# A change to a kernel

A Trainium2 kernel in raw Bass for eight cores. Each change is traced through the code before it is run; then its result is given, and at the end why.

## The inputs

From the reference program:

~~~python
D_MODEL = 2048
BATCH = 1
SEQ = 512
DEPTH = 1
DEC_BATCH = 8
DEC_SEQ = 16
PAST_LEN = 1024
CHUNK = 64
HEAD_DIM = 128
H_FOX = 8
H_BAND = 8
W_FOX = H_FOX * HEAD_DIM
W_BAND = H_BAND * HEAD_DIM
LEFT_CHUNKS = 8
BAND_CHUNKS = LEFT_CHUNKS + 1
BAND_WINDOW = LEFT_CHUNKS * CHUNK
REL_MAX = 128
Q_BLOCK = 128
N_KEYS = 128
N_EXPERTS = N_KEYS * N_KEYS
PEER_HEADS = 8
PEER_TOPK = 16
PEER_QDIM = 256
PEER_HALF = PEER_QDIM // 2
PEER_BLOCK = 128
EPS = 1e-6
FORGET_BIAS = 3.0
ADA_SCALE = 0.5
C_IN = 3 * W_FOX + H_FOX + 3 * W_BAND + 2 * D_MODEL
kernel_name = 'fox_band_peer_adaln_streaming_step'
_drawn_inputs = setup_inputs
def setup_inputs(seed: int = 0) -> dict:
    key = jax.random.key(seed)
    ks = jax.random.split(key, 24)
    nrm = lambda k, shape, s: jax.random.normal(k, shape, jnp.float32) * s
    band_len = min(BAND_WINDOW, PAST_LEN)
    return {
        'x_prompt': nrm(ks[0], (BATCH, SEQ, D_MODEL), 1.0),
        'x_sample': nrm(ks[1], (DEC_BATCH, DEC_SEQ, D_MODEL), 1.0),
        'c_prompt': nrm(ks[2], (BATCH, D_MODEL), 1.0),
        'c_sample': nrm(ks[3], (DEC_BATCH, D_MODEL), 1.0),
        'cache_fox_k': nrm(ks[4], (DEPTH, DEC_BATCH, PAST_LEN, H_FOX, HEAD_DIM), 1.0),
        'cache_fox_v': nrm(ks[5], (DEPTH, DEC_BATCH, PAST_LEN, H_FOX, HEAD_DIM), 1.0),
        'cache_fox_logf': jax.nn.log_sigmoid(FORGET_BIAS + nrm(ks[6], (DEPTH, DEC_BATCH, PAST_LEN, H_FOX), 1.0)),
        'cache_band_k': nrm(ks[7], (DEPTH, DEC_BATCH, band_len, H_BAND, HEAD_DIM), 1.0),
        'cache_band_v': nrm(ks[8], (DEPTH, DEC_BATCH, band_len, H_BAND, HEAD_DIM), 1.0),
        'w_ada': nrm(ks[9], (DEPTH, D_MODEL, 6 * D_MODEL), ADA_SCALE * D_MODEL ** -0.5),
        'b_ada': nrm(ks[10], (DEPTH, 6 * D_MODEL), 0.01),
        'norm_mix': 1.0 + nrm(ks[11], (DEPTH, D_MODEL), 0.01),
        'norm_ffn': 1.0 + nrm(ks[12], (DEPTH, D_MODEL), 0.01),
        'w_in': nrm(ks[13], (DEPTH, D_MODEL, C_IN), D_MODEL ** -0.5),
        'b_forget': FORGET_BIAS + nrm(ks[14], (DEPTH, H_FOX), 0.5),
        'rel_bias': nrm(ks[15], (DEPTH, H_BAND, 2 * REL_MAX + 1), 0.5),
        'w_branch_fox': nrm(ks[16], (DEPTH, W_FOX, D_MODEL), W_FOX ** -0.5),
        'w_branch_band': nrm(ks[17], (DEPTH, W_BAND, D_MODEL), W_BAND ** -0.5),
        'w_out': nrm(ks[18], (DEPTH, D_MODEL, D_MODEL), D_MODEL ** -0.5),
        'w_query': nrm(ks[19], (DEPTH, D_MODEL, PEER_HEADS * PEER_QDIM), D_MODEL ** -0.5),
        'sub_keys': nrm(ks[20], (DEPTH, PEER_HEADS, 2, N_KEYS, PEER_HALF), PEER_HALF ** -0.5),
        'expert_u': nrm(ks[21], (DEPTH, N_EXPERTS, D_MODEL), D_MODEL ** -0.5),
        'expert_v': nrm(ks[22], (DEPTH, N_EXPERTS, D_MODEL), 1.0),
        'norm_final': 1.0 + nrm(ks[23], (D_MODEL,), 0.01),
    }
def setup_inputs(seed=0):
    import zlib
    import numpy as np
    out = dict(_drawn_inputs(seed))
    spreads = {}
    factors = {'cache_fox_logf': 13.344,
     'cache_band_k': 2.686,
     'norm_mix': 5.972,
     'norm_ffn': 11.108,
     'rel_bias': 2.801,
     'norm_final': 33.128}
    for name, (base, spread) in spreads.items():
        noise = np.random.default_rng([zlib.crc32(name.encode()), seed]).standard_normal(out[name].shape)
        drawn = base * np.exp(spread * noise) if base else spread * noise
        out[name] = __import__('jax').numpy.asarray(drawn.astype(out[name].dtype))
    for name, factor in factors.items():
        out[name] = (out[name] * factor).astype(out[name].dtype)
    return out
~~~

## The kernel

This version passes the check below. Parts that the changes do not touch are left out, as marked.

~~~python
from contextlib import ExitStack
import numpy as np
import concourse.bass as bass
from concourse import mybir
F32 = mybir.dt.float32
F32R = mybir.dt.float32r
U32 = mybir.dt.uint32
ALU = mybir.AluOpType
ACT = mybir.ActivationFunctionType
AX = mybir.AxisListType
P = 128
CORES = 8
D = 2048
DC = D // P
TP = 512
NB, TS = 8, 16
CH = TP // CORES
OWN = TS + CH
T = TS + TP
HALF = T // 2
H, HD = 8, 128
PAIRS = H // 2
PW = 2 * TS
PAST, BW = 1024, 512
REL = 128
QUAD = 32
WIDE = 512
NBLK = D // WIDE
QK_SCALE = HD ** -0.5
EPS = 1e-6
NEG = -1e30
LOWEST = -3e38
NKEY, TOPK = 128, 16
NEXP = NKEY * NKEY
ADA_BLOCKS = 6 * NBLK
ADA_FIRST = 2 * NBLK
ADA_LATE = ADA_BLOCKS - 2
ADA_ORDER = [half * NBLK + j for j in range(NBLK) for half in (1, 0)] + list(range(ADA_FIRST, ADA_BLOCKS))
CHUNKS = DC // NBLK
PARTS = 4
QUERIES = 4
TILE = 1024
KPT = TILE // WIDE
HEAD = 2 * P
HEAD_TILES = DC * HEAD // TILE
RAW, SPLIT = 8, 3
AHEAD = 3
RING = 6
GROUPS = 4
PER_GROUP = OWN // GROUPS
class Chip:
    def __init__(self, nc, ctx):
        self.nc, self.ctx = nc, ctx
        self.psum = ctx.enter_context(nc.psum_tensor("psum", [P, 8 * WIDE], F32))
        self.out_ready = self.sem("out_ready")
        self.out_read = self.sem("out_read")
        self.filled = 0
        self.emptied = 0
        self.products = 0
        self.full_at = []
    def sb(self, name, shape, dt=F32, ctx=None):
        return (ctx or self.ctx).enter_context(self.nc.sbuf_tensor(name, shape, dt))
    def sem(self, name):
        return self.nc.alloc_semaphore(name=name)
    def bank(self, b, n=1):
        return self.psum[:, b * WIDE:(b + n) * WIDE]
    def slot(self, u):
        return self.bank(2 * (u % 2)), self.bank(2 * (u % 2) + 1)
    def take_slot(self, pe):
        u = self.filled
        self.filled += 1
        if u >= 2:
            pe.wait_ge(self.out_read, u - 1)
        return self.slot(u)
    def count_fill(self):
        self.products += 1
        self.full_at.append((self.out_ready, self.products))
    def full_slot(self, dve):
        u = self.emptied
        self.emptied += 1
        dve.wait_ge(*self.full_at[u])
        return self.slot(u)
class WeightStream:
# ... lines 84 to 104 left out
    def open_splits(self, ctx):
        self.hi, self.lo = ([self.c.sb(f"weight_{half}{s}", [P, TILE], F32R, ctx) for s in range(SPLIT)] for half in ("hi", "lo"))
    def ready_splits(self, wholes, splits, extra, reach):
        until = splits
        while until < min(splits + extra, len(self.split_at)) and self.split_at[until] < wholes + splits + reach:
            until += 1
        return until
    def load(self, sp, until):
        while self.issued < min(until, len(self.plan)):
            n = self.issued
            if n >= RAW:
                before = n - RAW
                kind = self.plan[before][0]
                if kind == "whole":
                    sp.wait_ge(self.whole_used, self.count[before] + 1)
                else:
                    sp.wait_ge(self.divided[kind], self.cut[before] + 1)
            sp.dma_start(self.raw[:, n % RAW], self.plan[n][1]).then_inc(self.loaded[n % RAW], 16)
            self.issued += 1
    def round(self, act, until):
        while self.cut_hi < until:
            j = self.cut_hi
            n = self.split_at[j]
            self.cut_hi += 1
            act.wait_ge(self.loaded[n % RAW], 16 * (n // RAW + 1))
            if j >= SPLIT:
                act.wait_ge(self.split_used, j - SPLIT + 1)
            act.activation(self.hi[j % SPLIT][:], self.raw[:, n % RAW], ACT.Copy).then_inc(self.rounded, 1)
    def subtract(self, eng, who, until):
        while self.cut_lo[who] < until:
            j = self.cut_lo[who]
            n = self.split_at[j]
            self.cut_lo[who] += 1
            if self.plan[n][0] != who:
                continue
            eng.wait_ge(self.rounded, j + 1)
            eng.tensor_tensor(self.lo[j % SPLIT][:], self.raw[:, n % RAW], self.hi[j % SPLIT][:].bitcast(F32),
                              ALU.subtract).then_inc(self.divided[who], 1)
    def next_split(self, pe):
        j = self.used_split
        n = self.split_at[j]
        self.used_split += 1
        pe.wait_ge(self.divided[self.plan[n][0]], self.cut[n] + 1)
        return self.hi[j % SPLIT], self.lo[j % SPLIT]
    def next_whole(self, pe):
        n = self.whole_at[self.used_whole]
        self.used_whole += 1
        pe.wait_ge(self.loaded[n % RAW], 16 * (n // RAW + 1))
        return self.raw[:, n % RAW]
def load_consts(c, inp, names):
    k = {n: c.sb(f"const_{n}", list(inp[n].shape)) for n in names}
    at = 0
    for name, width in FIRST:
        k[name] = k["first"][:, at:at + width]
        at += width
    return k
class Ada:
    def __init__(self, c, ws, k):
        self.c, self.ws, self.k = c, ws, k
        self.cond_act = k["cond"]
        self.rows = [c.sb(f"ada_rows{b}", [P, WIDE]) for b in range(2)]
        self.features = c.sb("ada_features", [P, ADA_FIRST * 4, 2])
        self.staged = c.sb("ada_staged", [OWN, WIDE])
        self.dram = c.nc.dram_tensor("ada_tokens", [ADA_BLOCKS - ADA_FIRST, OWN, WIDE], F32, kind="Internal").ap()
        self.rows_ready, self.cond_ready = c.sem("ada_rows_ready"), c.sem("cond_ready")
        self.stored = c.sem("ada_stored")
    def multiply_tile(self, pe, n, i):
        bank = self.c.bank(4 + n % 2)
        if i == 0 and n >= 2:
            pe.wait_ge(self.rows_ready, n - 1)
        if i == 2 and n >= ADA_FIRST:
            m = n - ADA_FIRST
            pick = self.k["ident"][0:ADA_BLOCKS - ADA_FIRST, m:m + 1].broadcast_to([ADA_BLOCKS - ADA_FIRST, QUAD])
            pe.matmul(bank[0:QUAD, :], pick, self.k["b_late"][:], start=False, stop=False, skip_group_check=True)
        w = self.ws.next_whole(pe)
        for kk in range(KPT):
            chunk = i * KPT + kk
            q = (chunk + (n >= ADA_FIRST and chunk >= 4)) % 4
            mm = pe.matmul(bank[q * QUAD:(q + 1) * QUAD, :], self.cond_act[:, chunk, :], w[:, kk * WIDE:(kk + 1) * WIDE],
                           start=(chunk < 4), stop=(chunk >= DC - 4), skip_group_check=True)
        mm.then_inc(self.ws.whole_used, 1)
    def multiply(self, pe, n):
        for i in range(WIDE_TILES):
            self.multiply_tile(pe, n, i)
    def copy(self, dve, n):
        dve.wait_ge(self.ws.whole_used, self.last_tile[n] + 1)
        if n >= 2:
            dve.wait_ge(*self.c.full_at[self.turned_slot[n - 2]])
        dve.tensor_copy(self.rows[n % 2][:], self.c.bank(4 + n % 2)).then_inc(self.rows_ready, 1)
    def turn(self, pe, n):
        c = self.c
        a, _ = c.take_slot(pe)
        pe.wait_ge(self.rows_ready, n + 1)
        if n < ADA_FIRST:
            for f in range(4):
                mm = pe.matmul(a[:, f * 2:(f + 1) * 2], self.rows[n % 2][:, f * P:(f + 1) * P],
                               self.k["add_features"][:], start=True, stop=True)
        else:
            mm = pe.matmul(a[0:OWN, :], self.k["add_tokens"][:], self.rows[n % 2][:], start=True, stop=True)
        mm.then_inc(c.out_ready, 1)
        c.count_fill()
    def keep(self, dve, n):
        c = self.c
        self.turned_slot[n] = c.emptied
        a, _ = c.full_slot(dve)
        if n < ADA_FIRST:
            at = slice(4 * ADA_ORDER[n], 4 * ADA_ORDER[n] + 4)
            op = dve.tensor_tensor(self.features[:, at, :], a[:, 0:8].rearrange("p (f c) -> p f c", c=2),
                                   self.k["b_first"][:, at].unsqueeze(2).broadcast_to([P, 4, 2]), ALU.add)
        else:
            m = n - ADA_FIRST
            if n >= ADA_LATE:
                dve.tensor_copy(self.late[:, m * WIDE:(m + 1) * WIDE], a[0:OWN, :]).then_inc(c.out_read, 1)
                return
            if m:
                dve.wait_ge(self.stored, 16 * m)
            op = dve.tensor_copy(self.staged[:], a[0:OWN, :])
        op.then_inc(c.out_read, 1)
    def store(self, act, n, read):
        m = n - ADA_FIRST
        act.wait_ge(self.c.out_read, read)
        act.dma_start(self.dram[m], self.staged[:]).then_inc(self.stored, 16)
def wide_tile(ws, pe, out, x_hi, x_lo, i, tiles):
    w_hi, w_lo = ws.next_split(pe)
    for kk in range(KPT):
        chunk, at = i * KPT + kk, slice(kk * WIDE, (kk + 1) * WIDE)
        pe.matmul(out, x_hi(chunk), w_hi[:, at], start=(chunk == 0), stop=False, skip_group_check=True)
        pe.matmul(out, x_hi(chunk), w_lo[:, at], start=False, stop=False, skip_group_check=True)
        mm = pe.matmul(out, x_lo(chunk), w_hi[:, at], start=False, stop=(chunk == tiles * KPT - 1), skip_group_check=True)
    mm.then_inc(ws.split_used, 1)
def whole_product(ws, pe, out, x, tiles, second_half=None):
    for i in range(tiles):
        if second_half and i == tiles // 2:
            pe.wait_ge(*second_half)
        w = ws.next_whole(pe)
        for kk in range(KPT):
            chunk = i * KPT + kk
            mm = pe.matmul(out, x(chunk), w[:, kk * WIDE:(kk + 1) * WIDE], start=(chunk == 0),
                           stop=(chunk == tiles * KPT - 1), skip_group_check=True)
        mm.then_inc(ws.whole_used, 1)
    return ws.whole_used, ws.used_whole
def narrow_product(ws, pe, out, x_hi, x_lo):
    kt = TILE // P
    for i in range(DC // kt):
        w_hi, w_lo = ws.next_split(pe)
        for kk in range(kt):
            chunk, at = i * kt + kk, slice(kk * P, (kk + 1) * P)
            for j, (w, x) in enumerate(((w_hi, x_hi), (w_hi, x_lo), (w_lo, x_hi))):
                for h in range(2):
                    mm = pe.matmul(out[h][:, 0:HALF], w[:, at], x[:, chunk, h * HALF:(h + 1) * HALF],
                                   start=(chunk == 0 and j == 0), stop=(chunk == DC - 1 and j == 2))
        mm.then_inc(ws.split_used, 1)
    ws.c.full_at.append((ws.split_used, ws.used_split))
# ... lines 258 to 274 left out
WIDE_TILES = DC // KPT
# ... lines 276 to 290 left out
    ada = [(n, i) for n in range(ADA_FIRST, ADA_LATE) for i in range(WIDE_TILES)]
    wide = [(b, i) for b in range(QUERIES + 2 * NBLK) for i in range(WIDE_TILES)]
    turns, stores = [], []
    def some_ada(count):
        steps.extend(stores)
        stores.clear()
        for n in turns:
            steps.append(("ada_turn", n))
            stores.append(("ada_store", n))
        turns.clear()
        for n, i in ada[:count]:
            steps.append(("ada", n, i))
            if i == WIDE_TILES - 1:
                turns.append(n)
        del ada[:count]
    def some_wide(count):
        for b, i in wide[:count]:
            steps.append(("wide", b, i))
            if i == WIDE_TILES - 1:
                stores.append(("query_turn", b) if b < QUERIES else ("gate_store", b - QUERIES))
        del wide[:count]
# ... lines 312 to 319 left out
    for step in (("forget",), ("forget_turn",), ("forget_sum",), ("scores", 0), ("turn_v", 0), ("turn", 0), ("values", 0), ("pad", 0)):
        steps.append(step)
        if step[0] in ("forget", "forget_turn", "scores", "turn_v"):
# ... lines 323 to 344 left out
    for step in (("scores", last), ("turn_v", last), ("turn", last), ("s_scores", 1), ("values", last), ("s_vrows", 1),
                 ("s_turn", 1), ("s_values", 1), ("s_back", 1)):
# ... lines 347 to 351 left out
def tiles_of_step(step):
    return {"kv": 2, "ada": 1, "wide": 1, "part": 1}.get(
        step[0], (8, 4)[step[1]] if step[0] in ("s_scores", "s_values") else 0)
def earlier_splits(plan):
    moved, passed = [], []
    for tile in plan:
        at = len(moved)
        if tile[0] != "whole":
            while at and len(moved) - at < AHEAD and moved[at - 1][0] == "whole" and passed[at - 1] < SPLIT - 1:
                at -= 1
                passed[at] += 1
        moved.insert(at, tile)
        passed.insert(at, 0)
    return moved
# ... lines 366 to 369 left out
    for step in steps:
        n = tiles_of_step(step)
        if step[0] in ("ada", "s_scores", "s_values"):
# ... lines 373 to 380 left out
def mix_stage(c, inp, ws, ada, k, y_t, gate_rows, proj, logf_out):
# ... lines 382 to 384 left out
    with ExitStack() as tmp:
        sb = lambda name, shape, dt=F32: c.sb(name, shape, dt, tmp)
# ... lines 387 to 401 left out
        bias = cum[:, 2:4, :]
# ... lines 403 to 406 left out
        staged = sb("gate_staged", [OWN, WIDE])
# ... lines 408 to 433 left out
        bias_in = [c.sem(f"band_bias_in{b}") for b in range(2)]
        kv_stored = [c.sem(f"kv_stored{b}") for b in range(2)]
        L = [n + TS for n in past]
        emptied, u = {}, c.emptied + 1
        for step in steps:
# ... lines 439 to 445 left out
        with nc.Block() as block:
            @block.sync
            def _(sp):
                sp.dma_start(k["cond"][:], inp["cond"]).then_inc(cond_in, 16)
                for q in range(4):
                    sp.dma_start(x[:, 4 * q:4 * q + 4, :], inp["x_features"][:, 4 * q:4 * q + 4, :]).then_inc(x_in[q], 16)
                ws.load(sp, ws.mix_from + RAW)
            @block.gpsimd
            def _(pool):
                for step in steps:
                    if step[0] == "norm":
                        for i in range(step[1] * CHUNKS, (step[1] + 1) * CHUNKS, 2):
                            pool.wait_ge(hi, i + 1)
                            pool.tensor_tensor(xm_lo[:, i, :], value[:, i % 4, :], xm_hi[:, i, :].bitcast(F32),
                                               ALU.subtract).then_inc(lo_pool, 1)
                    elif step == ("part", NBLK - 1, PARTS - 1):
                        pool.wait_ge(lo_dve, DC // 2)
                        pool.wait_ge(lo_pool, DC // 2)
                        pool.wait_ge(forget_parts, NBLK)
                        pool.memset(q_pad, 0.0).then_inc(zeroed, 1)
                    ws.subtract(pool, "pool", limits[step][0])
            @block.tensor
            def _(pe):
# ... lines 469 to 472 left out
                for i in range(DC):
                    pe.wait_ge(squared["dve" if i % 2 else "act"], i // 2 + 1)
                    for h in range(2):
                        mm = pe.matmul(sums[h][:, 0:HALF], k["ones"][:], value[:, i % 4, h * HALF:(h + 1) * HALF],
# ... lines 477 to 480 left out
                for step in steps:
                    name = step[0]
                    if name == "part":
                        j, u = step[1], step[2]
                        if step[1:] == (NBLK - 1, 0):
                            pe.wait_ge(later_in, 16 * len(LATER))
                        if u == 0:
                            pe.wait_ge(lo_pool, (j + 1) * CHUNKS // 2)
# ... lines 489 to 595 left out
                    elif name == "s_scores":
# ... lines 597 to 600 left out
                        pe.wait_ge(exped, place[step])
                        pe.wait_ge(c.out_read, kv_slot[PAIRS - 1] if r == 0 else kv_slot[2 * PAIRS - 1])
                        q_flat = q_pad.rearrange("p h n -> p (h n)")
                        def stationary(h):
                            return q_flat[:, h * P + h // 2 * PW:h * P + (h // 2 + 1) * PW]
# ... lines 606 to 639 left out
                    elif name == "s_turn":
# ... lines 641 to 648 left out
                        a, _ = c.take_slot(pe)
                        pe.transpose(a[0:TS, 0:P], s_prob[:, past[r]:L[r]], k["ident"][:]).then_inc(c.out_ready, 1)
                        c.count_fill()
                        probs["s", r] = c.filled
# ... lines 653 to 676 left out
            def _(act):
# ... lines 678 to 693 left out
                for step in steps:
# ... lines 695 to 697 left out
                    if name == "norm":
                        act.wait_ge(mult_ready, step[1] + 1)
                        for i in range(step[1] * CHUNKS, (step[1] + 1) * CHUNKS):
# ... lines 701 to 706 left out
                            act.activation(value[:, i % 4, 0:TS], x[:, i, 0:TS], ACT.Identity, scale=mult[:, i, 1:2],
                                           bias=ada.features[:, i, 1:2]).then_inc(affine, 1)
                        ws.round(act, limits[step][0])
                    elif name == "forget_sum":
                        act.wait_ge(c.out_read, emptied[step])
                        for b in range(2):
                            act.dma_start(bias[:, b, :], inp["band_bias"][b]).then_inc(bias_in[b], 16)
                    elif name == "forget":
                        act.wait_ge(f_step, 4)
                        act.activation(ex, ex, ACT.Exp).then_inc(f_act, 1)
                        act.wait_ge(f_act, 1)
                        act.activation(lg, ex, ACT.Ln, bias=1.0).then_inc(f_act, 1)
                    elif name == "forget_turn":
                        act.wait_ge(f_step, 6)
# ... lines 721 to 725 left out
                    elif name == "scores":
                        i = place[step]
                        act.wait_ge(maxed, i + 1)
                        act.activation(prob[:], prob[:], ACT.Exp, scale=-1.0, bias=stat[:, 0:1], accum_out=stat[:, 1:2]).then_inc(exped, 1)
                        if step[1] == PAIRS - 1:
                            act.wait_ge(exped, i + 1)
                            act.dma_start(k["mask"][:], inp["band_mask"]).then_inc(mask_in, 16)
                        elif PAIRS <= step[1] < 2 * PAIRS - 2:
                            b = step[1] % 2
                            act.dma_start(bias[:, b, :], inp["band_bias"][step[1] - PAIRS + 2]).then_inc(bias_in[b], 16)
                        elif step[1] == 2 * PAIRS - 1:
                            act.dma_start(s_bias[:, 0:L[1]], inp["sample_bias"]).then_inc(s_bias_in, 16)
                    elif name == "gate_store":
                        act.wait_ge(wide_read, QUERIES + step[1] + 1)
                        act.dma_start(gate_rows[step[1]], staged[:]).then_inc(gate_stored, 16)
                    elif name == "ada_store":
                        ada.store(act, step[1], emptied["ada_turn", step[1]])
                    elif name == "s_scores":
                        i, r = place[step], step[1]
                        act.wait_ge(maxed, i + 1)
                        act.activation(s_prob[:, 0:L[r]], c.bank(4, 3)[:, 0:L[r]], ACT.Exp, bias=stat[:, 0:1],
                                       accum_out=stat[:, 1:2]).then_inc(exped, 1)
                for b in range(2):
                    act.wait_ge(kv_stored[b], 16 * PAIRS)
                act.wait_ge(gate_stored, 16 * 2 * NBLK)
                act.wait_ge(ada.stored, 16 * (ADA_LATE - ADA_FIRST))
                act.wait_ge(logf_stored, 16)
            @block.vector
            def _(dve):
                def read(op):
                    op.then_inc(c.out_read, 1)
                def softmax(i, scores, p_out, add=None):
                    dve.wait_ge(scored, i + 1)
                    if i:
                        dve.wait_ge(probed, i)
                    if add is None:
                        dve.tensor_reduce(stat[:, 0:1], scores, AX.X, ALU.max, negate=True).then_inc(maxed, 1)
                    else:
                        dve.tensor_tensor_reduce(out=p_out, in0=scores, in1=add, scale=-1.0, scalar=-LOWEST, op0=ALU.add,
                                                 op1=ALU.min, accum_out=stat[:, 0:1]).then_inc(maxed, 1)
                    dve.wait_ge(exped, i + 1)
                    dve.reciprocal(stat[:, 2:3], stat[:, 1:2]).then_inc(recip, 1)
                    dve.wait_ge(recip, i + 1)
                    dve.tensor_scalar(p_out, p_out, stat[:, 2:3], None, ALU.mult).then_inc(probed, 1)
                for i in range(1, DC, 2):
                    if i % 4 == 1:
# ... lines 772 to 786 left out
                for step in steps:
# ... lines 788 to 827 left out
                    elif name == "forget":
                        dve.wait_ge(later_in, 16 * len(LATER))
                        a, b = c.full_slot(dve)
                        dve.tensor_scalar(z[:, 0:HALF], a[0:H, 0:HALF], k["b_forget"][:], None, ALU.add)
                        dve.tensor_scalar(z[:, HALF:T], b[0:H, 0:HALF], k["b_forget"][:], None, ALU.add).then_inc(f_step, 1)
                        dve.wait_ge(f_step, 1)
                        dve.sem_inc(c.out_read, 1)
                        dve.tensor_scalar(mn, z[:], 0.0, None, ALU.min).then_inc(f_step, 1)
                        dve.tensor_scalar(ex, z[:], 0.0, None, ALU.max).then_inc(f_step, 1)
                        dve.wait_ge(f_step, 3)
                        dve.tensor_tensor(ex, mn, ex, ALU.subtract).then_inc(f_step, 1)
# ... lines 839 to 852 left out
                    elif name == "wide" and step[2] == WIDE_TILES - 1:
                        n, rows = step[1], c.bank(7)[0:OWN, :]
                        dve.wait_ge(ws.split_used, wide_full[n])
                        if n < QUERIES:
                            dve.tensor_scalar(q_rows[:, n % 2, :], rows, QK_SCALE, None, ALU.mult).then_inc(wide_read, 1)
                            continue
                        g = n - QUERIES
                        if g:
                            dve.wait_ge(gate_stored, 16 * g)
                        dve.tensor_copy(staged[:], rows).then_inc(wide_read, 1)
                    elif name == "query_turn":
                        n = step[1]
# ... lines 865 to 882 left out
                    elif name == "scores":
                        p = step[1]
                        add = k["mask"][:]
                        if p >= PAIRS:
                            add = bias[:, p % 2, :]
                            dve.wait_ge(bias_in[p % 2], 16 * ((p - PAIRS) // 2 + 1))
                            dve.wait_ge(mask_in, 16)
                            dve.tensor_tensor(add, add, k["mask"][:], ALU.add).then_inc(masked, 1)
                            dve.wait_ge(masked, p - PAIRS + 1)
                        elif p == 0:
                            dve.wait_ge(later_in, 16 * len(LATER))
                        softmax(place[step], c.bank(6), prob[:], add)
                    elif name == "turn_v":
# ... lines 896 to 937 left out
def final_stage(c, inp, ws, ada, k, y_t, gate_rows, x_own, idx_t, gate_t, x_norm, ada_rows, y_out):
    nc = c.nc
    with ExitStack() as tmp:
        sb = lambda name, shape, dt=F32: c.sb(name, shape, dt, tmp)
        rows = sb("expert_rows", [P, RING, D])
        x_hi, x_lo = (sb(f"token_{n}", [P, D], F32R) for n in ("hi", "lo"))
        pick = [sb(f"pick_token{b}", [P, P], F32R) for b in range(4)]
# ... lines 945 to 971 left out
        (cleared, x_split, picked, spread, dotted, zeroed, gelu, gated, widened, summed, copied, joined, added, done, square_done, root, stored) = (
            c.sem(f"expert_{n}") for n in ("cleared", "x_split", "picked", "spread", "dotted", "zeroed", "gelu", "gated", "widened", "summed",
                                            "copied", "joined", "added", "done", "square", "root", "stored"))
        small_in, keys_in, ada_in = c.sem("third_in"), c.sem("sub_keys_in"), c.sem("ada_in")
        gates_in = [c.sem(f"gates_in{r}") for r in range(2)]
        sem = {n: c.sem(f"third_{n}") for n in ("gated", "scaled", "x2", "squares", "root", "xn", "raised", "modulated", "shifted", "step", "exp", "found")}
# ... lines 978 to 981 left out
        def query_slot(eng, m, which):
            u = first_query + 2 * m + which
            eng.wait_ge(*c.full_at[u])
            return c.slot(u)[0]
        ada.late = ada_rows
        with nc.Block() as block:
            @block.sync
            def _(sp):
                branch, out = ws.mix_from + 2 * NBLK * H // KPT, ws.mix_from + 2 * NBLK * H // KPT + NBLK * WIDE_TILES
                for r in range(2):
                    sp.dma_start(sig[:, r, :].rearrange("t (n c) -> t n c", c=WIDE),
                                 gate_rows[r * NBLK:(r + 1) * NBLK].rearrange("n t c -> t n c")).then_inc(gates_in[r], 16)
                ws.load(sp, branch)
                early = ADA_LATE - ADA_FIRST
                for first, last in ((0, NBLK), (NBLK, early)):
                    sp.dma_start(ada_rows[:, first * WIDE:last * WIDE].rearrange("t (n c) -> t n c", c=WIDE),
                                 ada.dram[first:last].rearrange("n t c -> t n c")).then_inc(ada_in, 16)
                    if first == 0:
                        sp.dma_start(x_own[:], inp["x_own"]).then_inc(small_in, 16)
                        ws.load(sp, branch + RAW)
                sp.dma_start(gain, inp["norm_ffn"].broadcast_to([OWN, D])).then_inc(small_in, 16)
                ws.load(sp, out)
                sp.dma_start(keys, inp["sub_keys"]).then_inc(keys_in, 16)
                ws.load(sp, end)
                sp.wait_ge(ws.whole_used, len(ws.whole_at))
                sp.dma_start(last_gain, inp["norm_final"].broadcast_to([OWN, D])).then_inc(gain_in, 16)
                for i, half in enumerate((slice(0, D // 2), slice(D // 2, D))):
                    sp.wait_ge(done, 4 + i)
                    sp.dma_start(y_out[:, half], x_norm[:, half]).then_inc(stored, 16)
                sp.wait_ge(stored, 32)
            @block.tensor
            def _(pe):
                def turn_half(src, half):
                    slot = c.take_slot(pe)
                    for i in range(8):
                        mm = pe.transpose(slot[i // 4][:, (i % 4) * OWN:(i % 4 + 1) * OWN],
                                          src[:, (half * 8 + i) * P:(half * 8 + i + 1) * P], k["ident"][0:OWN, 0:OWN])
                    mm.then_inc(c.out_ready, 1)
                    c.count_fill()
                    return c.filled
                for g in range(NBLK):
                    fox_full.append(whole_product(ws, pe, c.bank(NBLK + g)[0:OWN, :], lambda i: y_t[:, 0, i, :], H // KPT))
# ... lines 1024 to 1043 left out
                def query_turn(m):
                    a, _ = c.take_slot(pe)
                    pe.wait_ge(query_in, m + 1)
                    for i in range(2):
                        mm = pe.transpose(a[:, i * OWN:(i + 1) * OWN], q_rows[:, m % 2, i * P:(i + 1) * P], k["ident"][0:OWN, 0:OWN])
                    mm.then_inc(c.out_ready, 1)
                    c.count_fill()
                def query_scores(m):
                    turned = c.filled
                    a, _ = c.take_slot(pe)
                    pe.wait_ge(c.out_read, turned)
                    for i in range(2):
                        mm = pe.matmul(a[0:OWN, i * P:(i + 1) * P], q_t[:, m % 2, i, :], keys[:, 2 * m + i, :], start=True, stop=True)
                    mm.then_inc(c.out_ready, 1)
                    c.count_fill()
# ... lines 1059 to 1080 left out
                a, _ = c.take_slot(pe)
                pe.transpose(a[:, 0:OWN], found[:, 0, :], k["ident"][0:OWN, 0:OWN]).then_inc(c.out_ready, 1)
                c.count_fill()
                pe.wait_ge(sem["found"], 2)
                a, _ = c.take_slot(pe)
                pe.transpose(a[:, 0:OWN], found[:, 2, :], k["ident"][0:OWN, 0:OWN]).then_inc(c.out_ready, 1)
                c.count_fill()
                for n in range(ADA_LATE, ADA_BLOCKS):
                    ada.turn(pe, n)
                pe.wait_ge(c.out_read, c.filled)
                pe.wait_ge(ada.rows_ready, ADA_BLOCKS)
                pe.wait_ge(x_split, 2)
                for t in range(OWN):
# ... lines 1094 to 1113 left out
                for n in range(NBLK):
                    pe.wait_ge(copied, n + 1)
                    pe.matmul(c.bank(4 + n)[0:OWN, :], k["ungroup"][:], sums[:, n * WIDE:(n + 1) * WIDE], start=True,
                              stop=True).then_inc(joined, 1)
            @block.scalar
            def _(act):
                for r in range(2):
                    act.wait_ge(gates_in[r], 16)
                    act.activation(sig[:, r, :], sig[:, r, :], ACT.Sigmoid).then_inc(sem["gated"], 1)
                act.activation(col[:, 3 + NBLK:4 + NBLK], k["ones"][0:OWN, 0:1], ACT.Sqrt)
                for n in range(NBLK):
                    act.wait_ge(sem["x2"], n + 1)
                    act.activation(sig[:, 1, n * WIDE:(n + 1) * WIDE], x_own[:, n * WIDE:(n + 1) * WIDE], ACT.Square,
                                   accum_out=col[:, 3 + n:4 + n]).then_inc(sem["squares"], 1)
                act.wait_ge(sem["xn"], 1)
                act.activation(col[:, 1:2], col[:, 1:2], ACT.Sqrt).then_inc(sem["root"], 1)
                act.wait_ge(cleared, 2)
                act.wait_ge(sem["modulated"], NBLK)
                act.activation(x_hi[0:OWN, :], x_norm[:], ACT.Copy).then_inc(x_split, 1)
                def exp_best(n):
                    act.wait_ge(sem["shifted"], n + 1)
                    act.activation(best[:, 2 * n:2 * n + 2], best[:, 2 * n:2 * n + 2], ACT.Exp).then_inc(sem["exp"], 1)
                for m in range(H):
                    act.wait_ge(*query_full[m])
                    act.activation(q_rows[:, m % 2, :], c.bank(6 + m % 2)[0:OWN, 0:HEAD], ACT.Copy).then_inc(query_in, 1)
                    a = query_slot(act, m, 0)
                    act.activation(q_t[:, m % 2], a[:, 0:2 * OWN].rearrange("p (i t) -> p i t", t=OWN),
                                   ACT.Copy).then_inc(c.out_read, 1)
                    a = query_slot(act, m, 1)
                    act.activation(score[:, 2 * m:2 * m + 2, :], a[0:OWN, 0:HEAD].rearrange("t (m k) -> t m k", k=NKEY),
                                   ACT.Copy).then_inc(c.out_read, 1)
                    if m % 2 == 0 and m:
                        exp_best(m // 2 - 1)
                exp_best(NBLK - 1)
                for t in range(OWN):
                    if t >= 4:
                        act.wait_ge(spread, t - 3)
                    act.activation(pick[t % 4][:], k["ones"][:], ACT.Copy, scale=k["ident"][:, t:t + 1]).then_inc(picked, 1)
                act.wait_ge(dotted, OWN)
                act.activation(weight[:], hidden[:], ACT.Gelu).then_inc(gelu, 1)
                act.activation(last_col[:, 3 + NBLK:4 + NBLK], k["ones"][0:OWN, 0:1], ACT.Sqrt)
                for n in range(NBLK):
                    act.wait_ge(added, n + 1)
                    at = slice(n * WIDE, (n + 1) * WIDE)
                    act.activation(last_square[:, at], x_own[:, at], ACT.Square, accum_out=last_col[:, 3 + n:4 + n]).then_inc(square_done, 1)
                act.wait_ge(done, 2)
                act.activation(last_col[:, 1:2], last_col[:, 1:2], ACT.Sqrt).then_inc(root, 1)
            @block.vector
            def _(dve):
                def read(op):
                    op.then_inc(c.out_read, 1)
                def keep_turned(half):
                    slot = c.full_slot(dve)
                    for j in range(2):
                        at = slice(half * 8 + j * 4, half * 8 + j * 4 + 4)
                        op = dve.tensor_copy(mixed[:, at, :], slot[j][:, 0:4 * OWN].rearrange("p (i t) -> p i t", t=OWN))
                    read(op)
# ... lines 1171 to 1217 left out
                def after(op):
                    op.then_inc(sem["step"], 1)
                    stepped[0] += 1
                    dve.wait_ge(sem["step"], stepped[0])
# ... lines 1222 to 1257 left out
                        op = dve.tensor_tensor(onehot[s], k["iota"][0:OWN, :].unsqueeze(1).unsqueeze(1).broadcast_to(grid),
                                               rank[:, s, hs].unsqueeze(3).broadcast_to(grid), ALU.is_equal)
# ... lines 1260 to 1305 left out
                for n, at in enumerate(blocks):
                    dve.tensor_copy(sums[:, at], c.bank(n)).then_inc(copied, 1)
                for n, at in enumerate(blocks):
                    dve.wait_ge(joined, n + 1)
# ... lines 1310 to 1325 left out
            def _(pool):
                for buf in (x_hi, x_lo):
                    pool.memset(buf[:].bitcast(F32), 0.0).then_inc(cleared, 1)
                pool.memset(wide_w[:], 0.0).then_inc(zeroed, 1)
                pool.wait_ge(c.out_read, c.indexed)
                for i in range(2 * OWN):
                    if i >= RING:
                        before = i - RING
                        if before < OWN:
                            pool.wait_ge(dotted, before + 1)
                        else:
                            pool.wait_ge(summed, before - OWN + 1)
                    table = inp["expert_u"] if i < OWN else inp["expert_v"]
                    t = i % OWN
                    pool.indirect_dma_start(out=rows[:, i % RING, :], out_offset=None, in_=table,
                                            in_offset=bass.IndirectOffsetOnAxis(ap=idx_t[:, t:t + 1], axis=0)).then_inc(
                                                gathered[i % RING], 16)
FIRST = (("ones", P), ("add_features", 2), ("b_first", 2 * DC), ("norm_mix", DC))
LATER = ("ident", "add_heads", "add_tokens", "b_late", "b_forget", "mask", "pick_heads", "head_rows", "new_mask", "iota", "ungroup")
CONSTS = ("cond", "first") + LATER
def build(nc, inp, proj, logf, y_out):
    with ExitStack() as ctx:
        c = Chip(nc, ctx)
        plan, counts, last_tile, whole = [], {}, {}, 0
        source = {"kv": ("w_kv", "pool"),
                  "part": ("w_kv_first", "pool"), "ada": ("w_ada", "whole"), "wide": ("w_wide", "dve")}
        for step in mix_schedule():
            n = tiles_of_step(step)
            if not n:
                continue
            if step[0] in ("s_scores", "s_values"):
                tiles = inp[("fox", "band")[step[1]] + ("_k" if step[0] == "s_scores" else "_v")]
                plan += [("whole", tiles[i]) for i in range(n)]
                whole += n
                continue
            array, kind = source[step[0]]
            if step[0] == "ada":
                plan.append((kind, inp[array][ADA_ORDER[step[1]] * WIDE_TILES + step[2]]))
                whole += 1
                last_tile[step[1]] = whole - 1
                continue
            at = counts.get(step[0], 0)
            plan += [(kind, inp[array][at + i]) for i in range(n)]
            counts[step[0]] = at + n
        plan = earlier_splits(plan)
        mix_from = len(plan)
        for array in ("w_branch", "w_out", "w_peer_query"):
            plan += [("whole", inp[array][i]) for i in range(inp[array].shape[0])]
            whole += inp[array].shape[0]
        for n in range(ADA_LATE, ADA_BLOCKS):
            plan += [("whole", inp["w_ada"][n * WIDE_TILES + i]) for i in range(WIDE_TILES)]
            whole += WIDE_TILES
            last_tile[n] = whole - 1
        k = load_consts(c, inp, CONSTS)
        ws = WeightStream(c, plan)
        ws.mix_from = mix_from
        ada = Ada(c, ws, k)
        ada.last_tile, ada.turned_slot = last_tile, {}
        gate_rows = nc.dram_tensor("gate_rows", [2 * NBLK, OWN, WIDE], F32, kind="Internal").ap()
        y_t = c.sb("mixer_out", [P, 2, H, OWN])
        mix_stage(c, inp, ws, ada, k, y_t, gate_rows, proj, logf)
        x_own, x_norm = c.sb("x_own", [OWN, D]), c.sb("x_norm", [OWN, D])
        ada_rows = c.sb("ada_rows", [OWN, (ADA_BLOCKS - ADA_FIRST) * WIDE])
        idx_t, gate_t = c.sb("expert_index", [P, OWN], U32), c.sb("expert_gate", [P, OWN])
        final_stage(c, inp, ws, ada, k, y_t, gate_rows, x_own, idx_t, gate_t, x_norm, ada_rows, y_out)
def wide_tiles(w):
    d, n = w.shape
    return np.ascontiguousarray(w.reshape(d // P // KPT, KPT, P, n // WIDE, WIDE).transpose(3, 0, 2, 1, 4)).reshape(-1, P, TILE)
def head_tiles(w):
    d, n = w.shape
    kt = TILE // HEAD
    return np.ascontiguousarray(w.reshape(d // P // kt, kt, P, n // HEAD, HEAD).transpose(3, 0, 2, 1, 4)).reshape(-1, P, TILE)
def narrow_tiles(w):
    d, n = w.shape
    kt = TILE // P
    return np.ascontiguousarray(w.reshape(d // P // kt, kt, P, n // P, P).transpose(3, 0, 2, 1, 4)).reshape(-1, P, TILE)
def shared_layout(a):
# ... lines 1403 to 1414 left out
    pick_heads = np.zeros((H, PAIRS, P), np.float32)
    for h in range(H):
        pick_heads[h, h // 2, (h % 2) * CH:(h % 2 + 1) * CH] = 1
    add_features = np.zeros((P, 2), np.float32)
    add_tokens = np.zeros((P, OWN), np.float32)
    for q in range(P // QUAD):
        add_features[q * QUAD, 0] = add_features[q * QUAD + 1, 1] = 1
        add_tokens[q * QUAD, TS:] = 1
        add_tokens[q * QUAD + 1, :TS] = 1
    head_rows = np.repeat(np.eye(H, dtype=np.float32), TS, axis=1)
    i = np.arange(TS)
    new_mask = np.tile(np.where(i[None, :] <= i[:, None], 0, NEG).astype(np.float32), (H, 1))
    ungroup = np.zeros((P, OWN), np.float32)
    for t in range(OWN):
        ungroup[(t % GROUPS) * QUAD + t // GROUPS, t] = 1
    d = BW + i[:, None] - np.arange(BW + TS)[None, :]
    b_ada = a["b_ada"][0]
    return {
        "w_ada": wide_tiles(a["w_ada"][0]),
        "first": np.concatenate([np.ones((P, P), np.float32), add_features, feature_major(b_ada[:2 * D]),
                                 feature_major(a["norm_mix"][0])], axis=1),
        "b_late": np.ascontiguousarray(b_ada[2 * D:].reshape(-1, WIDE)),
        "norm_ffn": a["norm_ffn"][0][None], "norm_final": a["norm_final"][None],
        "w_forget": np.ascontiguousarray(np.pad(w_in[:, f0:f1], ((0, 0), (0, QUAD - H))).reshape(DC, P, QUAD).transpose(1, 0, 2)),
        "w_wide": np.concatenate([wide_tiles(np.concatenate([part["fq"], part["bq"]], axis=1)), wide_tiles(w_in[:, g0:])]),
        "w_kv": narrow_tiles(np.concatenate(pairs[4:], axis=1)),
        "w_kv_first": np.ascontiguousarray(np.concatenate(pairs[:4], axis=1).reshape(NBLK, CHUNKS, P, PARTS, 2, P).transpose(
            0, 3, 2, 4, 1, 5)).reshape(-1, P, TILE),
        "w_branch": np.concatenate([wide_tiles(a[n][0]) for n in ("w_branch_fox", "w_branch_band")]),
        "w_out": wide_tiles(a["w_out"][0]), "w_peer_query": head_tiles(a["w_query"][0]),
        "b_forget": np.ascontiguousarray(a["b_forget"][0][:, None]),
        "sub_keys": np.ascontiguousarray(a["sub_keys"][0].reshape(2 * H, NKEY, P).transpose(2, 0, 1)),
        "expert_u": a["expert_u"][0], "expert_v": a["expert_v"][0],
        "sample_bias": np.ascontiguousarray(a["rel_bias"][0][:, np.clip(d, -REL, REL) + REL].reshape(H * TS, BW + TS)),
        "ident": eye, "add_heads": np.pad(np.tile(np.eye(H, dtype=np.float32), (P // QUAD, 1, 1)), ((0, 0), (0, QUAD - H), (0, 0))).reshape(P, H), "add_tokens": add_tokens,
        "pick_heads": pick_heads, "head_rows": head_rows, "new_mask": new_mask,
        "iota": np.tile(np.arange(TOPK, dtype=np.float32), (P, 1)), "ungroup": ungroup,
    }
# ... lines 1453 to 1478 left out
def kernel(**inputs):
# ... lines 1480 to 1485 left out
    inp = {n[3:]: nc.dram_tensor(n, v.shape, mybir.dt.from_np(v.dtype), kind="ExternalInput").ap()
           for n, v in maps[0].items()}
    proj = nc.dram_tensor("out_kv", [2 * PAIRS, 4, P, OWN], F32, kind="ExternalOutput").ap()
    logf = nc.dram_tensor("out_logf", [H, OWN], F32, kind="ExternalOutput").ap()
    y_out = nc.dram_tensor("out_y", [OWN, D], F32, kind="ExternalOutput").ap()
# ... lines 1491 to 1502 left out
~~~

## The check

Each version is built for the chip and then run in the instruction-level simulator with its race detector on. The run must end, and the outputs must be finite and agree with the reference within bounds. A version can fail by a data race, a semaphore race, a deadlock, NaN or inf, wrong values, a read of memory that it has not written, or a refusal by the build. The simulator fills memory that was never written with NaN and refuses most reads of bytes that still belong to an earlier tile.

## Change 1, to the kernel above

~~~diff
--- before.py
+++ after.py
@@ -164,22 +164,20 @@
         self.cond_act = k["cond"]
         self.rows = [c.sb(f"ada_rows{b}", [P, WIDE]) for b in range(2)]
         self.features = c.sb("ada_features", [P, ADA_FIRST * 4, 2])
-        self.staged = c.sb("ada_staged", [OWN, WIDE])
+        self.staged = [c.sb(f"ada_staged{b}", [OWN, WIDE]) for b in range(2)]
         self.dram = c.nc.dram_tensor("ada_tokens", [ADA_BLOCKS - ADA_FIRST, OWN, WIDE], F32, kind="Internal").ap()
         self.rows_ready, self.cond_ready = c.sem("ada_rows_ready"), c.sem("cond_ready")
-        self.stored = c.sem("ada_stored")
+        self.stored = [c.sem(f"ada_stored{b}") for b in range(2)]
+        self.bias_in = [c.sem(f"ada_bias_in{b}") for b in range(2)]
+        self.late_bias_in = c.sem("ada_late_bias_in")
     def multiply_tile(self, pe, n, i):
         bank = self.c.bank(4 + n % 2)
         if i == 0 and n >= 2:
             pe.wait_ge(self.rows_ready, n - 1)
-        if i == 2 and n >= ADA_FIRST:
-            m = n - ADA_FIRST
-            pick = self.k["ident"][0:ADA_BLOCKS - ADA_FIRST, m:m + 1].broadcast_to([ADA_BLOCKS - ADA_FIRST, QUAD])
-            pe.matmul(bank[0:QUAD, :], pick, self.k["b_late"][:], start=False, stop=False, skip_group_check=True)
         w = self.ws.next_whole(pe)
         for kk in range(KPT):
             chunk = i * KPT + kk
-            q = (chunk + (n >= ADA_FIRST and chunk >= 4)) % 4
+            q = chunk % 4
             mm = pe.matmul(bank[q * QUAD:(q + 1) * QUAD, :], self.cond_act[:, chunk, :], w[:, kk * WIDE:(kk + 1) * WIDE],
                            start=(chunk < 4), stop=(chunk >= DC - 4), skip_group_check=True)
         mm.then_inc(self.ws.whole_used, 1)
@@ -213,17 +211,22 @@
                                    self.k["b_first"][:, at].unsqueeze(2).broadcast_to([P, 4, 2]), ALU.add)
         else:
             m = n - ADA_FIRST
-            if n >= ADA_LATE:
-                dve.tensor_copy(self.late[:, m * WIDE:(m + 1) * WIDE], a[0:OWN, :]).then_inc(c.out_read, 1)
-                return
-            if m:
-                dve.wait_ge(self.stored, 16 * m)
-            op = dve.tensor_copy(self.staged[:], a[0:OWN, :])
+            rows = self.late[:, m * WIDE:(m + 1) * WIDE] if n >= ADA_LATE else self.staged[m % 2][:]
+            if n < ADA_LATE:
+                dve.wait_ge(self.bias_in[m % 2], 16 * (m // 2 + 1))
+            else:
+                dve.wait_ge(self.late_bias_in, 16)
+            op = dve.tensor_tensor(rows, a[0:OWN, :], rows, ALU.add)
         op.then_inc(c.out_read, 1)
+    def load_bias(self, act, n, bias):
+        m = n - ADA_FIRST
+        if m >= 2:
+            act.wait_ge(self.stored[m % 2], 16 * (m // 2))
+        act.dma_start(self.staged[m % 2][:], bias[:, m * WIDE:(m + 1) * WIDE].broadcast_to([OWN, WIDE])).then_inc(self.bias_in[m % 2], 16)
     def store(self, act, n, read):
         m = n - ADA_FIRST
         act.wait_ge(self.c.out_read, read)
-        act.dma_start(self.dram[m], self.staged[:]).then_inc(self.stored, 16)
+        act.dma_start(self.dram[m], self.staged[m % 2][:]).then_inc(self.stored[m % 2], 16)
 def wide_tile(ws, pe, out, x_hi, x_lo, i, tiles):
     w_hi, w_lo = ws.next_split(pe)
     for kk in range(KPT):
@@ -738,6 +741,8 @@
                     elif name == "gate_store":
                         act.wait_ge(wide_read, QUERIES + step[1] + 1)
                         act.dma_start(gate_rows[step[1]], staged[:]).then_inc(gate_stored, 16)
+                    elif name == "ada" and step[1] >= ADA_FIRST and step[2] == 0:
+                        ada.load_bias(act, step[1], inp["b_late"])
                     elif name == "ada_store":
                         ada.store(act, step[1], emptied["ada_turn", step[1]])
                     elif name == "s_scores":
@@ -748,7 +753,8 @@
                 for b in range(2):
                     act.wait_ge(kv_stored[b], 16 * PAIRS)
                 act.wait_ge(gate_stored, 16 * 2 * NBLK)
-                act.wait_ge(ada.stored, 16 * (ADA_LATE - ADA_FIRST))
+                for b in range(2):
+                    act.wait_ge(ada.stored[b], 16 * (ADA_LATE - ADA_FIRST) // 2)
                 act.wait_ge(logf_stored, 16)
             @block.vector
             def _(dve):
@@ -1000,6 +1006,8 @@
                         sp.dma_start(x_own[:], inp["x_own"]).then_inc(small_in, 16)
                         ws.load(sp, branch + RAW)
                 sp.dma_start(gain, inp["norm_ffn"].broadcast_to([OWN, D])).then_inc(small_in, 16)
+                sp.dma_start(ada_rows[:, early * WIDE:], inp["b_late"][:, early * WIDE:].broadcast_to(
+                    [OWN, (ADA_BLOCKS - ADA_LATE) * WIDE])).then_inc(ada.late_bias_in, 16)
                 ws.load(sp, out)
                 sp.dma_start(keys, inp["sub_keys"]).then_inc(keys_in, 16)
                 ws.load(sp, end)
@@ -1341,7 +1349,7 @@
                                             in_offset=bass.IndirectOffsetOnAxis(ap=idx_t[:, t:t + 1], axis=0)).then_inc(
                                                 gathered[i % RING], 16)
 FIRST = (("ones", P), ("add_features", 2), ("b_first", 2 * DC), ("norm_mix", DC))
-LATER = ("ident", "add_heads", "add_tokens", "b_late", "b_forget", "mask", "pick_heads", "head_rows", "new_mask", "iota", "ungroup")
+LATER = ("ident", "add_heads", "add_tokens", "b_forget", "mask", "pick_heads", "head_rows", "new_mask", "iota", "ungroup")
 CONSTS = ("cond", "first") + LATER
 def build(nc, inp, proj, logf, y_out):
     with ExitStack() as ctx:
@@ -1433,7 +1441,7 @@
         "w_ada": wide_tiles(a["w_ada"][0]),
         "first": np.concatenate([np.ones((P, P), np.float32), add_features, feature_major(b_ada[:2 * D]),
                                  feature_major(a["norm_mix"][0])], axis=1),
-        "b_late": np.ascontiguousarray(b_ada[2 * D:].reshape(-1, WIDE)),
+        "b_late": np.ascontiguousarray(b_ada[2 * D:][None]),
         "norm_ffn": a["norm_ffn"][0][None], "norm_final": a["norm_final"][None],
         "w_forget": np.ascontiguousarray(np.pad(w_in[:, f0:f1], ((0, 0), (0, QUAD - H))).reshape(DC, P, QUAD).transpose(1, 0, 2)),
         "w_wide": np.concatenate([wide_tiles(np.concatenate([part["fq"], part["bq"]], axis=1)), wide_tiles(w_in[:, g0:])]),
~~~

### Trace

1. The diff, in order.
 - `Ada.__init__`: `staged` becomes two [80, 512] tiles, `stored` two semaphores; `bias_in[0..1]` and `late_bias_in` are new.
 - `multiply_tile`: the `b_late` matmul into `bank[0:QUAD]` goes, and `q` becomes `chunk % 4` for every block (banks 4 and 5).
 - `keep`: `tensor_copy` becomes an in-place `tensor_tensor` add on `staged[m % 2]` or `late`, with waits on `bias_in` or `late_bias_in`.
 - `load_bias` is new (ACT queue); `store` uses parity.
 - The mix stage's scalar loop calls `load_bias` at `("ada", n, 0)`; its closing wait is per parity.
 - The final stage's SP loads bias into `ada_rows[:, early * WIDE:]`.
 - `b_late` leaves `LATER`; its host layout becomes [1, 8192].

2. PSUM accumulation. `start=(chunk < 4)` gives chunks 0..3 the quadrants 0..3, each with a start. Chunks 4..7 now land on 0..3 with start False, and so on to 12..15, which carry stop. Formerly the shift put chunk 4 on quadrant 1; each quadrant still receives four chunks. Could one quadrant's start clear another's partial sum? The Trainium skill's PSUM page makes the zero region bank × quadrants written, and each output is exactly one quadrant. `add_tokens` sums the rows `q * QUAD` or `q * QUAD + 1` over the four quadrants, so the chunk assignment does not alter the sum. No start is lost with the removed matmul: it had `start=False`.

3. Value of the bias. The old matmul put the bias on every row of quadrant 0, so the turn counted it once. The new `tensor_tensor(rows, a[0:OWN, :], rows, ALU.add)` adds it once per token row. The source `bias[:, m * WIDE:(m + 1) * WIDE]` is [1, 512], broadcast to [80, 512]. The host array `b_ada[2 * D:][None]` is 12288 − 4096 = 8192 long, and m = 15 ends at 8192. Block n = 8 + m keeps its natural order, since `ADA_ORDER` permutes only the first 8. The same bias reaches the same block, rounded in a different place.

4. Operand legality of that add: one PSUM input, one SBUF input, output fp32 in SBUF, all starting at partition 0. The one-PSUM-input limit holds, and there are not two SBUF tensor inputs. In-place at equal addresses element by element has no shifted overlap. The DMA source is DRAM with repeated rows; the destination names each element once.

5. Who writes `staged` before `keep` reads it?
 - m = 0: `load_bias` has no wait, first use of tile 0; `bias_in[0]` reaches 16; `keep` waits 16 * (0 + 1) = 16.
 - m = 1: tile 1, `bias_in[1]`, 16.
 - m = 2: ACT waits `stored[0] >= 16`, loads tile 0, `bias_in[0]` to 32; `keep` waits 32.
 - m = 7: waits `stored[1] >= 48`, after stores 1, 3, 5; `keep` waits 64.
 - m = 13: waits `stored[1] >= 96`, six stores; `keep` waits 112.
 
 Could a count mix two DMAs in flight? Load m + 2 is issued after the store of m has fully landed; that store followed `keep(m)` through `out_read`, and `keep(m)` had waited for load m. One DMA per semaphore is in flight, so partial increments cannot satisfy a later threshold.

6. The store of m waits `out_read >= emptied["ada_turn", n]`, and the add still carries `op.then_inc(c.out_read, 1)`, so the count of slot releases is unchanged for both branches (the early `return` used to have its own increment). Does the removed `dve.wait_ge(self.stored, 16 * m)` leave the DVE write unguarded against the store of m − 2? `keep(m)` waits for load m, which ACT issued only after `stored` covered m − 2: ordered.

7. Deadlock on ACT: can `load_bias(n)` wait for a store that stands later in ACT's own program? `some_ada` first emits pending stores, then turns, then tiles. Suppose block n − 2 ends in call k. Call k + 1 emits its turn and queues its store; call k + 2 emits the store before any tile. So block n's tile 0 must not fall in call k + 1.
 - With count 8 aligned, call k + 1 is block n − 1 and block n opens in k + 2, after the store.
 - With smaller counts, block n − 1's 8 tiles need still more calls.
 - Only a call that holds the whole of n − 1 and also reaches n would put the load before the store, for example more than 8 tiles in one call.
 
 The counts passed to `some_ada` are in left-out lines of `mix_schedule`. The 112 tiles (14 × 8) are taken in many places, since even one `for` over the first pair's steps tests four of its steps for insertion; nothing printed shows a count above 8. This stays open but unsupported.

8. Other cycles. Store n − 2 needs `keep(n − 2)`, which needs the PE turn n − 2 and load n − 2, all earlier in `steps`. `keep(n)` needs load n, issued at tile 0 of n, ahead of `("ada_turn", n)`. Every new edge points backwards in the schedule once step 7's order holds. The extra ACT pause delays `ws.round`, but the awaited DMA depends on no later rounding.

9. Closing waits: `16 * (ADA_LATE - ADA_FIRST) // 2` = 16 * 14 // 2 = 112; parities 0 and 1 get seven stores each, 7 × 16 = 112. The final stage's reads of `ada.dram` remain behind all stores.

10. Late blocks. `early` = 14, so the SP load covers columns 7168..8191, 1024 wide, equal to (24 − 22) * 512. `keep(22)` uses m = 14 and `keep(23)` m = 15; both wait `late_bias_in >= 16` on a semaphore with a single DMA. The earlier `ada_in` loads stop at 14 * 512 and do not overlap. `ada_rows` is allocated after the mix stage's stack has closed, and the new load sits in the same queue and block as the existing loads into that tile. SP issues it before `ws.load(sp, out)`, whereas the late turns come at the end of PE's query work; nothing SP waits for earlier depends on them.

11. Constants. `load_consts` reads shapes for the names in `CONSTS`, which no longer include `b_late`; `inp["b_late"]` still exists from `shared_layout`. Printed waits use `len(LATER)`, so they follow the shorter tuple. `k["b_late"]` has no remaining printed user.

12. Space: a second `staged` adds 512 * 4 = 2048 bytes per partition, and the dropped `const_b_late` [16, 512] frees 2048. Persistent growth is nil. Four more semaphores are allocated.

13. Weighing: no fault follows from the printed lines. The riskiest access is the bias DMA over `staged[m % 2]`, closed by `act.wait_ge(self.stored[m % 2], 16 * (m // 2))`; the residual doubt is the order of that wait against its own store in unseen counts, which would give a deadlock. The forecast is that the version passes.

Verdict before the run: it passes the check (chance of passing: 86 in 100).

### Result

The version passed the check. It also gave the right result on a Trainium2 chip.

## Why change 1 passed

A near version failed with a semaphore race:

~~~text
SemaphoreRace: DVE (I-7046) waits for semaphore $118 ada_bias_in >= 16, which can be met by Activation (I-6186) (incremented it to 16) and also by Activation (I-6219) (incremented it to 32): on hardware the wait may pass after either.
~~~

From that version to this one (the hunks that bear on the fault; one other is left out):

~~~diff
--- before.py
+++ after.py
@@ -168,5 +168,7 @@
         self.dram = c.nc.dram_tensor("ada_tokens", [ADA_BLOCKS - ADA_FIRST, OWN, WIDE], F32, kind="Internal").ap()
         self.rows_ready, self.cond_ready = c.sem("ada_rows_ready"), c.sem("cond_ready")
-        self.stored, self.bias_in = c.sem("ada_stored"), c.sem("ada_bias_in")
+        self.stored = [c.sem(f"ada_stored{b}") for b in range(2)]
+        self.bias_in = [c.sem(f"ada_bias_in{b}") for b in range(2)]
+        self.late_bias_in = c.sem("ada_late_bias_in")
     def multiply_tile(self, pe, n, i):
         bank = self.c.bank(4 + n % 2)
@@ -211,5 +213,8 @@
             m = n - ADA_FIRST
             rows = self.late[:, m * WIDE:(m + 1) * WIDE] if n >= ADA_LATE else self.staged[m % 2][:]
-            dve.wait_ge(self.bias_in, 16 * (m + 1) if n < ADA_LATE else 16 * (ADA_LATE - ADA_FIRST + 1))
+            if n < ADA_LATE:
+                dve.wait_ge(self.bias_in[m % 2], 16 * (m // 2 + 1))
+            else:
+                dve.wait_ge(self.late_bias_in, 16)
             op = dve.tensor_tensor(rows, a[0:OWN, :], rows, ALU.add)
         op.then_inc(c.out_read, 1)
@@ -217,10 +222,10 @@
         m = n - ADA_FIRST
         if m >= 2:
-            act.wait_ge(self.stored, 16 * (m - 1))
-        act.dma_start(self.staged[m % 2][:], bias[:, m * WIDE:(m + 1) * WIDE].broadcast_to([OWN, WIDE])).then_inc(self.bias_in, 16)
+            act.wait_ge(self.stored[m % 2], 16 * (m // 2))
+        act.dma_start(self.staged[m % 2][:], bias[:, m * WIDE:(m + 1) * WIDE].broadcast_to([OWN, WIDE])).then_inc(self.bias_in[m % 2], 16)
     def store(self, act, n, read):
         m = n - ADA_FIRST
         act.wait_ge(self.c.out_read, read)
-        act.dma_start(self.dram[m], self.staged[m % 2][:]).then_inc(self.stored, 16)
+        act.dma_start(self.dram[m], self.staged[m % 2][:]).then_inc(self.stored[m % 2], 16)
 def wide_tile(ws, pe, out, x_hi, x_lo, i, tiles):
     w_hi, w_lo = ws.next_split(pe)
@@ -1002,5 +1008,5 @@
                 sp.dma_start(gain, inp["norm_ffn"].broadcast_to([OWN, D])).then_inc(small_in, 16)
                 sp.dma_start(ada_rows[:, early * WIDE:], inp["b_late"][:, early * WIDE:].broadcast_to(
-                    [OWN, (ADA_BLOCKS - ADA_LATE) * WIDE])).then_inc(ada.bias_in, 16)
+                    [OWN, (ADA_BLOCKS - ADA_LATE) * WIDE])).then_inc(ada.late_bias_in, 16)
                 ws.load(sp, out)
                 sp.dma_start(keys, inp["sub_keys"]).then_inc(keys_in, 16)
~~~

The change could most easily have broken at the bias loads. Two of them can be in flight at once, since `load_bias` for m = 0 and m = 1 waits for nothing. The deciding rule comes from the message: a wait that different increments can meet may pass after either. The Trainium skill's DMA page gives the mechanism: two DMAs in flight on one semaphore can fill each other's count, so each in-flight slot needs its own.

The near version put all loads on one `ada_bias_in`. Its DVE wait for `>= 16` could be met by Activation I-6186 or I-6219, which raise it to 16 and 32: the first two loads, m = 0 and m = 1. A pass after the second would let the add read `staged[0]` before its own bias had landed.

Here `dve.wait_ge(self.bias_in[m % 2], 16 * (m // 2 + 1))` names one DMA. The next load on that parity is issued only after `act.wait_ge(self.stored[m % 2], 16 * (m // 2))`, so it follows the store of m − 2, which follows the add that waited for load m − 2. The late load, issued by SP, has `late_bias_in` to itself. `stored` is split the same way; whether a shared `stored` would also be reported is not run.

The trace in hindsight. The forecast was right. Step 5 decided it: it ran the parity counts and closed the mixing of two DMAs with "One DMA per semaphore is in flight". Recounted, its values hold: m = 7 waits for 48 and 64, m = 13 for 96 and 112. Step 9's 112 and step 10's columns 7168 to 8191 hold too. Step 7 has a false part: it says that smaller counts are safe and that only a call holding the whole of block n − 1 could put the load before the store. With calls of 6 tiles, tiles 6 to 11 end the first late block and tiles 12 to 17 open the third, so its load would come before the first block's store; calls of 8 that are not aligned do the same. Step 7 also rested on left-out lines, the counts passed to `some_ada` in `mix_schedule`, with its remark on insertions a guess; the completed run settles that doubt, as no deadlock arose. Step 13 named the `stored` wait as the riskiest point, for deadlock, while the near version's reported race lay on `bias_in`, which step 5 had already covered.

To carry over. When a single staging buffer becomes two, its loads may overlap and a wait is to name one DMA, check that each buffer's DMA has its own semaphore and that the next load on that semaphore is issued only after the previous count was waited for, or after the increments that this count covers have landed.
